# Start-up and mixer constant loads: moving four small DMAs from the ScalarE queue to the SP queue and regrouping the semaphores that guard them

A Trainium2 kernel in raw Bass, reviewed for correctness before it was run.

## The reference

~~~python
import math
import jax, jax.numpy as jnp
from jax import lax
import numpy as np
D_MODEL = 1024
BATCH = 1
SEQ = 256
DEPTH = 2
HEAD_DIM = 64
A_HEADS = D_MODEL // 256
A_VDIM = 2 * HEAD_DIM
A_QK_WIDTH = A_HEADS * 2 * HEAD_DIM
A_V_WIDTH = A_HEADS * A_VDIM
B_HEADS = D_MODEL // 128
B_WIDTH = B_HEADS * HEAD_DIM
IN_WIDTH = 2 * A_QK_WIDTH + A_V_WIDTH + 3 * B_WIDTH
MIX_WIDTH = A_V_WIDTH + B_WIDTH
D_FF = 2816
GRID_W = 64
NA_ROWS = 8
NA_COLS = 16
POOL_WINDOWS = (2, 4, 8, 16)
POOL_GROUPS = 4
POOL_GROUP_DIM = D_MODEL // POOL_GROUPS
ROPE_THETA = 10000.0
Q_BLOCK = 128
EPS = 1e-6
N_MOD = 9
N_EVEN = (DEPTH + 1) // 2
N_ODD = DEPTH // 2
NEG_INF = -1e30
kernel_name = "hybrid_diffattn_natten_pool_macaron_adaln"
def rmsnorm(x, g):
    xf = x.astype(jnp.float32)
    y = xf * lax.rsqrt(jnp.mean(xf * xf, axis=-1, keepdims=True) + EPS)
    return (y * g.astype(jnp.float32)).astype(x.dtype)
def modulate(h, shift, scale):
    return h * (1 + scale[:, None, :]) + shift[:, None, :]
def swiglu(h, w13, w2):
    a, b = jnp.split(h @ w13, 2, axis=-1)
    return (jax.nn.silu(a) * b) @ w2
def rope(x, pos):
    d = x.shape[-1]
    inv = ROPE_THETA ** (-jnp.arange(0, d, 2, dtype=jnp.float32) / d)
    ang = pos.astype(jnp.float32)[:, None] * inv[None, :]
    cos = jnp.cos(ang).astype(x.dtype)
    sin = jnp.sin(ang).astype(x.dtype)
    x1, x2 = x[..., : d // 2], x[..., d // 2:]
    return jnp.concatenate([x1 * cos - x2 * sin, x1 * sin + x2 * cos], axis=-1)
def diff_attention(q, k, v, qk_norm, lam_params, subln_g, lambda_init):
    B_, S, H, _, d = q.shape
    pos = jnp.arange(S)
    q = rope(rmsnorm(q, qk_norm[0]).transpose(0, 2, 3, 1, 4), pos)
    k = rope(rmsnorm(k, qk_norm[1]).transpose(0, 2, 3, 1, 4), pos)
    v = v.transpose(0, 2, 1, 3)
    lp = lam_params.astype(jnp.float32)
    lam = jnp.exp(jnp.sum(lp[0] * lp[1])) - jnp.exp(jnp.sum(lp[2] * lp[3])) + lambda_init
    scale = d ** -0.5
    nb = S // Q_BLOCK
    qb = q.reshape(B_, H, 2, nb, Q_BLOCK, d).transpose(3, 0, 1, 2, 4, 5)
    def block(qblk):
        s = jnp.einsum('bhmqd,bhmkd->bhmqk', qblk, k).astype(jnp.float32) * scale
        p = jax.nn.softmax(s, axis=-1)
        w = p[:, :, 0] - lam * p[:, :, 1]
        return jnp.einsum('bhqk,bhkv->bhqv', w.astype(v.dtype), v)
    o = lax.map(block, qb)
    o = o.transpose(1, 0, 3, 2, 4).reshape(B_, S, H, 2 * d)
    o = rmsnorm(o, subln_g) * (1.0 - lambda_init)
    return o.reshape(B_, S, H * 2 * d)
def neighbourhood_attention(q, k, v, qk_norm, rpb):
    B_, S, H, d = q.shape
    rows = S // GRID_W
    kr = min(NA_ROWS, rows)
    q = rmsnorm(q, qk_norm[0])
    k = rmsnorm(k, qk_norm[1])
    def to_grid(t):
        return t.reshape(B_, rows, GRID_W, H, d).transpose(1, 0, 3, 2, 4)
    qg, kg, vg = to_grid(q), to_grid(k), to_grid(v)
    col = jnp.arange(GRID_W)
    col_start = jnp.clip(col - NA_COLS // 2, 0, GRID_W - NA_COLS)
    col_in = (col[None, :] >= col_start[:, None]) & (col[None, :] < col_start[:, None] + NA_COLS)
    dc_idx = jnp.clip(col[None, :] - col[:, None] + NA_COLS - 1, 0, 2 * NA_COLS - 2)
    scale = d ** -0.5
    def row_block(args):
        qr, r = args
        rs = jnp.clip(r - kr // 2, 0, rows - kr)
        kb = lax.dynamic_slice_in_dim(kg, rs, kr, axis=0)
        vb = lax.dynamic_slice_in_dim(vg, rs, kr, axis=0)
        s = jnp.einsum('bhqd,rbhkd->bhqrk', qr, kb).astype(jnp.float32) * scale
        dr_idx = rs + jnp.arange(kr) - r + NA_ROWS - 1
        bias = rpb[:, dr_idx][:, :, dc_idx].transpose(0, 2, 1, 3)
        s = s + bias[None].astype(jnp.float32)
        s = jnp.where(col_in[:, None, :], s, NEG_INF)
        p = jax.nn.softmax(s.reshape(B_, H, GRID_W, kr * GRID_W), axis=-1)
        p = p.reshape(B_, H, GRID_W, kr, GRID_W).astype(vb.dtype)
        return jnp.einsum('bhqrk,rbhkd->bhqd', p, vb)
    o = lax.map(row_block, (qg, jnp.arange(rows)))
    return o.transpose(1, 0, 3, 2, 4).reshape(B_, S, H * d)
def even_mixer(h, w_in, w_out, a_qk_norm, a_lambda, a_subln, b_qk_norm, b_rpb, lambda_init):
    B_, S, _ = h.shape
    u = h @ w_in
    qa, ka, va, qb, kb, vb = jnp.split(u, 6, axis=-1)
    oa = diff_attention(qa.reshape(B_, S, A_HEADS, 2, HEAD_DIM),
                        ka.reshape(B_, S, A_HEADS, 2, HEAD_DIM),
                        va.reshape(B_, S, A_HEADS, A_VDIM),
                        a_qk_norm, a_lambda, a_subln, lambda_init)
    ob = neighbourhood_attention(qb.reshape(B_, S, B_HEADS, HEAD_DIM),
                                 kb.reshape(B_, S, B_HEADS, HEAD_DIM),
                                 vb.reshape(B_, S, B_HEADS, HEAD_DIM),
                                 b_qk_norm, b_rpb)
    return jnp.concatenate([oa, ob], axis=-1) @ w_out
def multiscale_pool(h, w_grp, b_grp, scale):
    B_, S, D = h.shape
    hf = h.astype(jnp.float32)
    cs = jnp.concatenate([jnp.zeros((B_, 1, D), jnp.float32), jnp.cumsum(hf, axis=1)], axis=1)
    t = jnp.arange(S)
    outs = []
    for g, w in enumerate(POOL_WINDOWS):
        lo = jnp.clip(t - w // 2, 0, S)
        hi = jnp.clip(t - w // 2 + w, 0, S)
        csg = cs[:, :, g * POOL_GROUP_DIM:(g + 1) * POOL_GROUP_DIM]
        seg = jnp.take(csg, hi, axis=1) - jnp.take(csg, lo, axis=1)
        outs.append(seg / (hi - lo).astype(jnp.float32)[None, :, None])
    pooled = jnp.concatenate(outs, axis=-1)
    y = (pooled - hf).astype(h.dtype).reshape(B_, S, POOL_GROUPS, POOL_GROUP_DIM)
    y = jnp.einsum('bsgi,gio->bsgo', y, w_grp).reshape(B_, S, D) + b_grp
    return y * scale
def setup_inputs(seed: int = 0) -> dict:
    key = jax.random.key(seed)
    ks = jax.random.split(key, 17)
    def nrm(k, shape, s):
        return jax.random.normal(k, shape, jnp.float32) * s
    return {
        "x": nrm(ks[0], (BATCH, SEQ, D_MODEL), 1.0),
        "c": nrm(ks[1], (BATCH, D_MODEL), 1.0),
        "ada_w": nrm(ks[2], (DEPTH, D_MODEL, N_MOD * D_MODEL), 0.02),
        "ada_b": nrm(ks[3], (DEPTH, N_MOD * D_MODEL), 0.02),
        "norm_g": 1.0 + nrm(ks[4], (DEPTH, 3, D_MODEL), 0.02),
        "ff_w13": nrm(ks[5], (DEPTH, 2, D_MODEL, 2 * D_FF), D_MODEL ** -0.5),
        "ff_w2": nrm(ks[6], (DEPTH, 2, D_FF, D_MODEL), D_FF ** -0.5),
        "w_in": nrm(ks[7], (N_EVEN, D_MODEL, IN_WIDTH), D_MODEL ** -0.5),
        "w_out": nrm(ks[8], (N_EVEN, MIX_WIDTH, D_MODEL), MIX_WIDTH ** -0.5),
        "a_qk_norm": 1.0 + nrm(ks[9], (N_EVEN, 2, HEAD_DIM), 0.02),
        "a_lambda": nrm(ks[10], (N_EVEN, 4, HEAD_DIM), 0.1),
        "a_subln": 1.0 + nrm(ks[11], (N_EVEN, A_VDIM), 0.02),
        "b_qk_norm": 1.0 + nrm(ks[12], (N_EVEN, 2, HEAD_DIM), 0.02),
        "b_rpb": nrm(ks[13], (N_EVEN, B_HEADS, 2 * NA_ROWS - 1, 2 * NA_COLS - 1), 0.1),
        "pool_w": nrm(ks[14], (N_ODD, POOL_GROUPS, POOL_GROUP_DIM, POOL_GROUP_DIM), POOL_GROUP_DIM ** -0.5),
        "pool_b": nrm(ks[15], (N_ODD, D_MODEL), 0.02),
        "pool_scale": 1.0 + nrm(ks[16], (N_ODD, D_MODEL), 0.1),
    }
def reference(x, c, ada_w, ada_b, norm_g, ff_w13, ff_w2, w_in, w_out, a_qk_norm, a_lambda,
              a_subln, b_qk_norm, b_rpb, pool_w, pool_b, pool_scale):
    B_, S, D = x.shape
    cond = jax.nn.silu(c)
    for layer in range(DEPTH):
        mod = (cond @ ada_w[layer] + ada_b[layer]).reshape(B_, N_MOD, D)
        sh1, sc1, g1, sh2, sc2, g2, sh3, sc3, g3 = [mod[:, i] for i in range(N_MOD)]
        h = modulate(rmsnorm(x, norm_g[layer, 0]), sh1, sc1)
        x = x + 0.5 * g1[:, None, :] * swiglu(h, ff_w13[layer, 0], ff_w2[layer, 0])
        h = modulate(rmsnorm(x, norm_g[layer, 1]), sh2, sc2)
        if layer % 2 == 0:
            e = layer // 2
            lambda_init = 0.8 - 0.6 * math.exp(-0.3 * layer)
            mix = even_mixer(h, w_in[e], w_out[e], a_qk_norm[e], a_lambda[e], a_subln[e],
                             b_qk_norm[e], b_rpb[e], lambda_init)
        else:
            o = layer // 2
            mix = multiscale_pool(h, pool_w[o], pool_b[o], pool_scale[o])
        x = x + g2[:, None, :] * mix
        h = modulate(rmsnorm(x, norm_g[layer, 2]), sh3, sc3)
        x = x + 0.5 * g3[:, None, :] * swiglu(h, ff_w13[layer, 1], ff_w2[layer, 1])
    return x
_drawn_inputs = setup_inputs
def setup_inputs(seed=0):
    import zlib
    import numpy as np
    out = dict(_drawn_inputs(seed))
    spreads = {}
    factors = {'norm_g': 5.25,
     'a_qk_norm': 8.0,
     'a_lambda': 4.857,
     'a_subln': 35.273,
     'b_qk_norm': 8.0,
     'b_rpb': 25.105,
     'pool_b': 54.131,
     'pool_scale': 3.188}
    for name, (base, spread) in spreads.items():
        noise = np.random.default_rng([zlib.crc32(name.encode()), seed]).standard_normal(out[name].shape)
        drawn = base * np.exp(spread * noise) if base else spread * noise
        out[name] = __import__('jax').numpy.asarray(drawn.astype(out[name].dtype))
    for name, factor in factors.items():
        out[name] = (out[name] * factor).astype(out[name].dtype)
    return out
~~~

## The kernel before

This version passed the check below.

Parts that the change does not touch are left out, as marked.

~~~python
import math
from contextlib import ExitStack
import numpy as np
import concourse.bass as bass
from concourse import mybir
P = 128
D = 1024
SEQ = 256
TT = SEQ // P
KT = D // P
DFF = 2816
NC = DFF // P
NMOD = 9
HD = 64
A_HEADS = 4
B_HEADS = 8
GRID_W = 64
ROWS = SEQ // GRID_W
NA_ROWS, NA_COLS = 8, 16
EPS = 1e-6
NEG = -1e30
LAM0 = 0.8 - 0.6 * math.exp(0.0)
SCALE = HD ** -0.5
WINDOWS = (2, 4, 8, 16)
F32 = mybir.dt.float32
F32R = mybir.dt.float32r
ACT = mybir.ActivationFunctionType
ALU = mybir.AluOpType
AX = mybir.AxisListType
FFN_PAIR = [0, 19, 30, 42]
WIN_PAIR, WOUT_PAIR, POOL_PAIR = 11, 17, 41
ADA_RING = 4
SUB_OF_FFN = [0, 2, 3, 5]
MIX_Y_BANK = (4, 2)
PAIRS = NC // 2
LAST = PAIRS - 1
VECTORS = (0, 1, 2, 3, 4, 6, 7, 5, 8, 9, 10, 15, 16, 11, 13, 12, 14, 17)
ADA_FIRST = [2, 8, 13, 17]
ADA_COUNT = [{2: 3, 3: 4, 4: 5, 5: 5, 6: 5, 7: 6, 8: 6, 9: 6}, {p: 5 for p in range(2, 10)},
             {p: 4 for p in range(2, 10)}, {2: 4, 3: 4}]
ACC_IN_XN = (1, 3, 5, 9, 11, 13, 15)
MOD_BANK = 6
ROW_TILES = (((5, 7), (1, 5, 7)), ((1, 5), (1, 3, 5)))
POOL_SHIFT, POOL_SCALE = 15, 14
ACOL_AT = (2, 4, 6, 8, 11, 10)
HLO = [0, 16, 40, 56, 72, 80]
HLO_MIX = 32
HHI = {0: 0, 1: 16, 2: 32, 3: 48, 5: 64}
HALVED = [(s, t) for s in range(1, 7) for t in range(TT)]
RS_AT = [0, 2, 9, 11, 13, 15]
POOL_BANK = [6, 7, 4, 5]
WIN_COLS = [0, 1, 3, 4, 2, 5]
WIN_SEGS = ("qa", "ka", "qb", "kb", "va", "vb")
PIECES = 2 * (FFN_PAIR[3] + PAIRS)
OWN_SLOTS, SLOTS = 4, 7
MIX_PIECES = range(2 * WIN_PAIR, 2 * FFN_PAIR[1])
POOL_PIECES = range(2 * POOL_PAIR, 2 * POOL_PAIR + 2)
RING_PIECES = range(2 * FFN_PAIR[3], 2 * FFN_PAIR[3] + 2)
BIAS_OVER = 2 * WOUT_PAIR - 1
ARENA_BUSY = [range(0, 4), range(18, 2 * FFN_PAIR[1]), range(76, 2 * FFN_PAIR[3])]
# ... lines 61 to 79 left out
SLOT, BEFORE = plan_slots()
# ... lines 81 to 139 left out
def mirrored(src):
    rows, (step, n) = src.ap[0], src.ap[1]
    return bass.AP(tensor=src.tensor, offset=src.offset + step * (GRID_W - 1),
                   ap=[rows, [step * GRID_W, n // GRID_W], [-step, GRID_W]])
def score_bank(u):
    if u < 2 * A_HEADS:
        return 6 + u % 2
    return (4 if u >= 2 * A_HEADS + 6 else 6) + u % 2
def row_bcast(src, n):
    return bass.AP(tensor=src.tensor, offset=src.offset, ap=[[0, P], [1, n]])
def build_program(nc, x_in, c_col, ada_w, ada_bT, norm_gT, ff_w13, ff_w2, w_in, w_out, a_qk_norm,
                  a_lambda, a_subln, b_qk_normT, b_rpb, pool_w, pool_b, pool_scale,
                  rope_cs, pool_avg, identity, exchange, out):
    ctx = ExitStack()
    with ctx:
        def sb(name, shape, dt=F32):
            return ctx.enter_context(nc.sbuf_tensor(name, shape, dt))
        def sem(name):
            return ctx.enter_context(nc.semaphore(name))
        def sb_with_alias(name, shape, alias, alias_shape, skip=0):
            at = (nc.sbuf_base + 31) // 32 * 32
            return sb(name, shape), nc.alloc_sbuf_tensor_at(alias, alias_shape, F32R, offset=at + 4 * skip)
        raw13, lo13 = sb_with_alias("raw13", [P, 4, 2048], "lo13", [P, 4, 2048])
        raw2, lo2_all = sb_with_alias("raw2", [P, 4, D], "lo2", [P, 4, D])
# ... lines 164 to 194 left out
        adab = sb("adab", [P, 2 * NMOD, KT])
        ngT = sb("ngT", [P, 6, KT])
        acol = sb("acol", [P, 6, KT])
        cond = sb("cond", [P, KT])
# ... lines 199 to 201 left out
        ones_r = sb("ones_r", [P, P], F32R)
        exch = sb("exch", [P, P])
        neg_half = sb("neg_half", [P, 32])
        ss = sb("ss", [P, 32])
        e_sq = sb("e_sq", [P, 2, 2 * A_HEADS])
        rstd = sb("rstd", [P, 48])
        q_rstd = rstd[:, 32:48].rearrange("p (t h) -> p h t", t=TT)
        gnorm = sb("gnorm", [P, 2, HD])
        bnorm = sb("bnorm", [P, 2])
        rope = arena[:, 5120:5248].rearrange("p (c t d) -> p c t d", c=2, t=TT)
        lamb = arena[:, 5248:5504].rearrange("p (a d) -> p a d", a=4)
        lo_01 = nc.alloc_sbuf_tensor_at("lo_01", [P, 2, 2048], F32R, offset=arena_at)
        row_r = nc.alloc_sbuf_tensor_at("row_r", [P, D], F32R, offset=arena_at + 4 * 8192)
        lo_2 = nc.alloc_sbuf_tensor_at("lo_2", [P, 2048], F32R, offset=arena_at + 4 * 6144)
        hi2_more = arena_r[:, 1024:3072].rearrange("p (q n) -> p q n", q=2)
        def hi2(Q):
# ... lines 218 to 220 left out
        def u_split(pair):
            return ((u_hi_own, u_lo_own), (arena_r[:, 0:512], arena_r[:, 512:1024]))[pair % 2]
        subln = sb("subln", [P, 1])
        lam = sb("lam", [P, 4])
        nmx = sb("nmx", [P, 16, TT])
        esum = sb("esum", [P, 16, TT])
        erec = sb("erec", [P, 16, TT])
        rope_g = sb("rope_g", [P, 2, TT, 2, HD])
        ps = ctx.enter_context(nc.psum_tensor("ps", [P, 8, 512], F32))
        first_ada = [ada[:, 2 * a:2 * a + 2, :].rearrange("p r (b n) -> p (r b) n", b=2) for a in range(2)]
# ... lines 231 to 245 left out
        def b_out(m):
            return ps[:, 2 + m, :].rearrange("p (t h d) -> p t h d", t=TT, d=HD)
        raw13_in = [sem(f"raw13_in{i}") for i in range(SLOTS + len(RING_PIECES))]
        raw2_in = [sem(f"raw2_in{i}") for i in range(4)]
# ... lines 250 to 265 left out
        h32_done, hhi_done, hlo_done = sem("h32_done"), sem("hhi_done"), sem("hlo_done")
        ident_in, adab_in = sem("ident_in"), sem("adab_in")
        small_in, x_in_sem, cond_done = sem("small_in"), sem("x_in_sem"), sem("cond_done")
        setup_done, half_set, bias_in, bias_done = sem("setup_done"), sem("half_set"), sem("bias_in"), sem("bias_done")
        lam_done, setup_step = sem("lam_done"), sem("setup_step")
# ... lines 271 to 318 left out
        def _(sp):
# ... lines 320 to 332 left out
            def load_piece(n):
                if n in RING_PIECES:
                    sp.wait_ge(ada_used, ada_count(16, KT - 1))
                elif BEFORE[n] >= 0:
                    sp.wait_ge(unit_used, BEFORE[n] + 1)
                if n in (BIAS_OVER + 5, BIAS_OVER + 6):
                    sp.wait_ge(biased, B_HEADS)
                src = piece_src(n)
                raw = unit_src(n)[0]
                if len(src.shape) == 4:
                    dst = raw.rearrange("p (h k c) -> p h k c", h=2, k=4)
                else:
                    dst = raw.rearrange("p (k c) -> p k c", k=4)
                sp.dma_start(dst, src).then_inc(raw13_in[SLOT[n]], 16)
            loaded = [4]
            def load_until(n):
                while loaded[0] < PIECES and BEFORE[loaded[0]] <= n:
                    load_piece(loaded[0])
                    loaded[0] += 1
            def load_w2(f, q):
                n = NC * f + q
                if n >= 4:
                    sp.wait_ge(w2_used, n - 3)
                sp.dma_start(raw2[:, n % 4, :], w2_v[f][:, q, :]).then_inc(raw2_in[n % 4], 16)
            def load_bias(t, half, rk):
                rq = 2 * t + half
                off = (rk - rq + NA_ROWS - 1) * (2 * NA_COLS - 1) + NA_COLS - GRID_W
                src = bass.AP(tensor=b_rpb.tensor, offset=off,
                              ap=[[1, GRID_W], [(2 * NA_ROWS - 1) * (2 * NA_COLS - 1), B_HEADS], [1, GRID_W]])
                sp.dma_start(bias[half * 64:half * 64 + 64, t, :, rk, :], src).then_inc(bias_in, 16)
            sp.dma_start(cond[:, :], c_col).then_inc(cond_done, 16)
            sp.dma_start(ident[:, :], identity).then_inc(ident_in, 16)
            def load_first(m):
                half, g, a = m // 4, m // 2 % 2, m % 2
                c0 = g * D + 512 * half
                sp.dma_start(first_ada[m], ada_v[0][:, 4 * a:4 * a + 4, c0:c0 + 512]).then_inc(first_in[m], 16)
            load_first(0)
            sp.dma_start(x[:, 0, :], x_v[:, 0, :]).then_inc(x_in_sem, 16)
            sp.dma_start(x[:, 1, :], x_v[:, 1, :]).then_inc(x_in_sem, 16)
            load_first(1)
            load_first(2)
            load_first(3)
            load_piece(0)
            load_first(4)
            load_first(5)
            load_piece(1)
            load_first(6)
            load_first(7)
            sp.wait_ge(first_used, tiles_summed(0, 1, len(sum_tiles(0, 1))))
            sp.wait_ge(first_rows, rows_done(0, 1))
            load_piece(2)
            load_w2(0, 0)
            load_w2(0, 1)
            load_piece(3)
            load_w2(0, 2)
            load_w2(0, 3)
            sp.wait_ge(first_used, tiles_summed(1, 1, len(sum_tiles(1, 1))))
            sp.wait_ge(first_rows, rows_done(1, 1))
            for f in range(4):
                for p in range(PAIRS):
                    load_until(2 * (FFN_PAIR[f] + p) + 1)
                    if (f, p) == (0, 1):
                        sp.wait_ge(hlo_done, HLO[0] + 16)
                        sp.dma_start(rope[:, :, :, :], rope_cs).then_inc(rope_in, 16)
                        sp.dma_start(lamb[:, :, :].rearrange("p a b -> p (a b)"), row_bcast(a_lambda, 4 * HD)
                                     ).then_inc(rope_in, 16)
                    if (f, p) == (1, 0):
                        sp.wait_ge(tp_fill, tp_head(3))
                    if 2 * p + 2 < NC:
                        if f or p:
                            load_w2(f, 2 * p + 2)
                            load_w2(f, 2 * p + 3)
                    elif f < 3:
                        load_w2(f + 1, 0)
                        load_w2(f + 1, 1)
                    if f == 0 and p >= PAIRS - 2:
                        sp.wait_ge(unit_used, last_in((4, 5), MIX_PIECES[0]) + 1)
                        for i in range(2 * ROWS):
                            load_bias(p - PAIRS + 2, i // ROWS, i % ROWS)
                if f == 0:
                    for n in MIX_PIECES:
                        load_until(n)
                if f == 2:
                    for n in POOL_PIECES:
                        load_until(n)
            sp.wait_ge(x_done, 2 * 5 + 1)
            sp.dma_start(out_v[:, 0, :], x[:, 0, :]).then_inc(out_sem, 16)
            sp.wait_ge(x_half, x_half_count(6, 1))
            sp.dma_start(out_v[:, 1, 0:512], x[:, 1, 0:512]).then_inc(out_sem, 16)
            sp.wait_ge(x_done, 2 * 5 + 2)
            sp.dma_start(out_v[:, 1, 512:D], x[:, 1, 512:D]).then_inc(out_sem, 16)
            sp.wait_ge(out_sem, 48)
        @block.gpsimd
        def _(pool):
            def ada_vector(g, first=0, last=KT):
                layer, v = divmod(VECTORS[g], NMOD)
                for j in range(first, last):
                    n = KT * g + j
                    if n >= 2 * KT + ADA_RING:
                        pool.wait_ge(ada_used, ada_count(*divmod(n - ADA_RING, KT)))
                    elif n == 2 * KT:
                        pool.wait_ge(first_used, tiles_summed(1, 1, len(sum_tiles(1, 1))))
                        pool.wait_ge(first_rows, rows_done(1, 1))
                    pool.dma_start(ada[:, j % ADA_RING, :], ada_v[layer][:, j, v * D:(v + 1) * D]
                                   ).then_inc(ada_in[j % ADA_RING], 16)
            nc.gpsimd.memset(neg_half[:, :], -0.5).then_inc(half_set, 1)
            def rms(width, wait_sem, wait_at, cols, tmp_at, plus, to):
                pool.wait_ge(wait_sem, wait_at)
                if width == 1:
                    nc.gpsimd.tensor_scalar(rstd[:, to], ss[:, cols], plus, EPS, ALU.add, ALU.add
                                            ).then_inc(rstd_tmp, 1)
                else:
                    nc.gpsimd.tensor_scalar(rstd[:, to], ss[:, cols], 1.0 / width, EPS, ALU.mult, ALU.add
                                            ).then_inc(rstd_tmp, 1)
                pool.wait_ge(rstd_tmp, tmp_at)
                nc.gpsimd.tensor_tensor(rstd[:, to], rstd[:, to], neg_half[:, cols], ALU.pow
                                        ).then_inc(rstd_done, 1)
            rms_n = [0]
            def next_rms(width, wait_sem, wait_at, cols, plus=0.0, to=None):
# ... lines 452 to 478 left out
            def qk_rms(n):
                cols = slice(16 * (n % 2), 16 * (n % 2) + 16)
                next_rms(HD, qred_done, n + 1, cols, to=None if n else slice(32, 48))
            qk_rms(0)
            ada_vector(7, ADA_RING, ADA_RING + 2)
# ... lines 484 to 509 left out
            for n, src in enumerate((pool_b, pool_scale)):
                if n == 0:
                    pool.wait_ge(x_done, 2 * TT)
                    pool.wait_ge(unit_used, last_in((SLOTS - 1,), POOL_PIECES[0]) + 1)
                pool.dma_start(v_sb[:, n, :], row_bcast(src, D)).then_inc(pool_in, 16)
            pool.wait_ge(unit_used, last_in((SLOTS - 2,), POOL_PIECES[0]) + 1)
            pool.dma_start(avg[:, :, :, :], pool_avg).then_inc(avg_in, 16)
# ... lines 517 to 521 left out
        def _(act):
# ... lines 523 to 620 left out
            def ffn(f):
# ... lines 622 to 635 left out
                        split_hi(n0 + 2 * p + 2)
                    if gated:
                        gate_copy(gate_of(g), 0, spare_bank(f, p) + 1)
                    if row is not None:
                        row_copy(row, 0, spare_bank(f, p) + 1)
                    split_hi(n0 + 2 * p + 3)
                    w2_high(Q0 + 2 * p)
                    if gated:
                        gate_copy(gate_of(g), 1, spare_bank(f, p) + 1)
                    if row is not None:
                        row_copy(row, 1, spare_bank(f, p) + 1)
                    g = sum_in_pair(f, p + 1)
                    if g is not None and is_split(g):
                        sum_high(g)
                    for g in range(2, len(VECTORS)):
                        if g != 7 and is_row(g) and first_pair(g) == (f, p + 1):
                            gate_start(g)
                    if (f, p) == (2, LAST - 2):
                        scale_diagonals()
                s = SUB_OF_FFN[f] + 1
                silu(f, LAST - 1)
                if f < 3:
                    split_hi(n0 + 2 * PAIRS)
                w2_high(Q0 + NC - 3)
                if f == 2:
                    pool_gate_high()
                u_high(f, LAST - 1)
                w2_high(Q0 + NC - 2)
                silu_tile(f, 0)
                w2_high(Q0 + NC - 1)
                u_high_tile(f, 0)
                if f < 3:
                    split_hi(n0 + 2 * PAIRS + 1)
                    norm_squares(s, 0, 0)
                    norm_squares(s, 0, 1)
                if f == 2:
                    split_hi(RING_PIECES[0])
                silu_tile(f, 1)
                if f < 2:
                    norm_out(s, 0, 0, 4)
                u_high_tile(f, 1)
                if f < 2:
                    norm_out(s, 0, 4, 8)
                if f == 2:
                    split_hi(RING_PIECES[1])
                if f < 3:
                    norm_squares(s, 1, 0)
                    norm_squares(s, 1, 1)
                if f == 2:
                    for half in range(2):
                        gate_copy(4, half, half)
            act.dma_start(adab[:, :, :], ada_bT).then_inc(adab_in, 16)
            act.dma_start(exch[:, :], exchange).then_inc(small_in, 16)
            act.dma_start(ngT[:, :, :], norm_gT).then_inc(small_in, 16)
            act.dma_start(gnorm[:, :, :].rearrange("p a b -> p (a b)"), row_bcast(a_qk_norm, 2 * HD)
                          ).then_inc(small_in, 16)
            act.dma_start(bnorm[:, :], b_qk_normT).then_inc(small_in, 16)
            act.dma_start(subln[:, :], bass.AP(tensor=a_subln.tensor, offset=a_subln.offset, ap=[[1, P], [1, 1]])
                          ).then_inc(small_in, 16)
            act.wait_ge(cond_done, 16)
            nc.scalar.activation(cond[:, :], cond[:, :], ACT.Silu).then_inc(cond_done, 1)
            act.wait_ge(adab_in, 16)
            act.wait_ge(ident_in, 16)
            norm_squares(0, 0)
            norm_squares(0, 1)
            split_hi(0)
            norm_out(0, 0, 0, 4)
            norm_out(0, 1, 0, 4)
            split_hi(1)
            split_hi(2)
            norm_out(0, 0, 4, 8)
            norm_out(0, 1, 4, 8)
            ffn(0)
            split_hi(2 * WIN_PAIR + 2)
            norm_out(1, 1)
            def win_evac(w, tiles=range(TT)):
                seg = WIN_SEGS[w]
                for t in tiles:
                    if seg[0] == "v":
                        c0 = 512 if seg == "vb" else 0
                        dst = v_sb[:, t, c0:c0 + 512]
                    else:
                        dst = qk_of(w)[:, t, :]
                    if t == 0:
                        act.wait_ge(seg_ps, w + 1)
                    else:
                        act.wait_ge(unit_used, 2 * WIN_PAIR + 2 * w + 2)
                    nc.scalar.activation(dst, ps[:, 4 + t, :], ACT.Copy).then_inc(win_out, 1)
            tp = [0]
            def tp_evac(dst, scale=1.0, mirror=False):
                tp[0] += 1
                act.wait_ge(tp_fill, tp[0])
                src = ps[:, (tp[0] - 1) % 2, :]
                if mirror:
                    src, dst = mirrored(src), dst.rearrange("p (g n) -> p g n", n=GRID_W)
                nc.scalar.activation(dst, src, ACT.Copy, scale=scale).then_inc(tp_out, 1)
            def qk_evac(ab, part):
                if ab == 1 and part == 0:
                    act.wait_ge(bnorm_done, 1)
                dst = (qkT, qkTb)[ab]
                for b in (2 * part, 2 * part + 1):
                    tp_evac(dst[:, 2 * b:2 * b + 2, :].rearrange("p b n -> p (b n)"),
                            1.0 if ab == 0 else bnorm[:, part:part + 1], mirror=ab == 1 and part == 0)
            def squares(n):
                act.wait_ge(win_out, 2 * n + 2)
                if n:
                    act.wait_ge(qred_done, n)
                nc.scalar.activation(gate[:, :].rearrange("p (t n) -> p t n", t=TT), qk_of(n), ACT.Square
                                     ).then_inc(sq_done, 1)
            def exps(u):
                act.wait_ge(nmx_done, u + 1)
                if u >= 4 and u < 2 * A_HEADS:
                    act.wait_ge(tp_fill, slot_free(u))
                for t in range(TT):
# ... lines 750 to 768 left out
            def a_output(m):
                act.wait_ge(mixa_ps, m + 1)
                nc.scalar.activation(hT_hi[:, 2 * m:2 * m + 2, :].rearrange("p j n -> p (j n)"), ps[:, 6 + m, :],
                                     ACT.Copy, scale=subln[:, 0:1]).then_inc(mixa_hi, 1)
            def b_output(m):
                tp[0] += 1
# ... lines 775 to 866 left out
        def _(dve):
            V = nc.vector
# ... lines 869 to 948 left out
            def first_acol(half):
                c = slice(4 * half, 4 * half + 4)
                dve.wait_ge(mod_done if half else half_cols, 2)
                V.scalar_tensor_tensor(acol[:, 0, c], modc[:, 1, c], 1.0, ngT[:, 0, c], ALU.add, ALU.mult
                                       ).then_inc(acol_done if half else half_acol, 1)
            def sum_low(g):
# ... lines 955 to 968 left out
            def make_acol(s):
                g = NMOD * (s // 3) + 3 * (s % 3)
                dve.wait_ge(mod_done, ACOL_AT[s])
                V.scalar_tensor_tensor(acol[:, s, :], modc[:, g + 1, :], 1.0, ngT[:, s, :], ALU.add, ALU.mult
                                       ).then_inc(acol_done, 1)
            def residual(s, t, sem_, at, part=None):
# ... lines 975 to 1074 left out
                if f < 3:
                    split_lo(nxt)
                w2_low(Q0 + NC - 3)
                if f == 2:
                    pool_scale_bias()
                    make_acol(5)
                    identity_less()
                    dve.wait_ge(gate_hi, 1)
                    V.tensor_tensor(acc_r[:, :], acc_of(16), row_r[:, :].bitcast(F32), ALU.subtract).then_inc(gate_lo, 1)
                u_low(f, LAST - 1)
                w2_low(Q0 + NC - 2)
                u_mul_tile(f, 0)
                w2_low(Q0 + NC - 1)
                u_low_tile(f, 0)
                if f < 2:
                    mod_half(g, 0, spare_bank(f, LAST) + 1)
                if f < 2:
                    make_acol(s)
                residual(s, 0, y0_half, s, part=0)
                residual(s, 0, y0_done, s, part=1)
                if f < 3:
                    split_lo(nxt + 1)
                if f < 2:
                    norm_scale(s, 0)
                elif f == 2:
                    pool_scaled(0)
                    pool_shifted(0)
                u_mul_tile(f, 1)
                if f < 2:
                    mod_half(g, 1, spare_bank(f, LAST) + 1)
                    norm_split(s, 0, ((0, 2), (2, 2)))
                elif f == 2:
                    split_lo(RING_PIECES[0], 0)
                u_low_tile(f, 1)
                if f < 2:
                    norm_split(s, 0, ((4, 4),))
                elif f == 2:
                    split_lo(RING_PIECES[0], 1)
                residual(s, 1, y1_half, f + 1, part=0)
                residual(s, 1, w2_used, NC * (f + 1), part=1)
                if f == 2:
                    for part in range(2):
                        pool_scaled(1, part)
                    for part in range(2):
                        pool_shifted(1, part)
                    split_lo(RING_PIECES[1], 0)
                elif f < 3:
                    norm_scale(s, 1)
                if f < 2:
                    norm_split(s, 1)
            def mixer_setup():
                dve.wait_ge(rope_in, 32)
                V.tensor_scalar(bnorm[:, 0:1], bnorm[:, 0:1], SCALE, None, ALU.mult).then_inc(bnorm_done, 1)
                V.tensor_scalar(gnorm[:, 0, :], gnorm[:, 0, :], SCALE, None, ALU.mult).then_inc(setup_step, 1)
                dve.wait_ge(setup_step, 1)
                for cs in range(2):
                    for t in range(TT):
                        V.tensor_tensor(rope_g[:, cs, t, :, :].rearrange("p q (h d) -> p (q h) d", d=32),
                                        gnorm[:, :, :].rearrange("p q (h d) -> p (q h) d", d=32),
                                        rope[:, cs, t, :].unsqueeze(1).to_broadcast([P, 4, 32]), ALU.mult
                                        ).then_inc(setup_step, 1)
                V.tensor_scalar(subln[:, 0:1], subln[:, 0:1], 1.0 - LAM0, None, ALU.mult).then_inc(setup_step, 1)
                V.tensor_tensor(lamb[:, 0:4:2, :], lamb[:, 0:4:2, :], lamb[:, 1:4:2, :], ALU.mult).then_inc(setup_step, 1)
                dve.wait_ge(setup_step, 7)
                V.tensor_reduce(lam[:, 0:2], lamb[:, 0:4:2, :], AX.X, ALU.add).then_inc(lam_done, 1)
            V.memset(ones[:, :], 1.0).then_inc(setup_done, 1)
            dve.wait_ge(setup_done, 1)
            V.tensor_copy(ones_r[:, :], ones[:, :]).then_inc(setup_done, 1)
            dve.wait_ge(cond_done, 17)
            for j in sum_tiles(0, 0):
                first_tile(0, 0, j)
                if j == 3:
                    norm_scale(0, 0)
                    norm_scale(0, 1)
            add_row(0, 0)
            for j in sum_tiles(0, 1):
                first_tile(0, 1, j)
            add_row(0, 1)
            dve.wait_ge(adab_in, 16)
            dve.wait_ge(small_in, 16 * 5)
            first_columns(0, 0)
            first_columns(0, 1)
            first_acol(0)
            first_tile(1, 0, sum_tiles(1, 0)[0])
            for t in range(TT):
                norm_split(0, t, ((0, 2), (2, 2)))
            split_lo(0)
            for j in sum_tiles(1, 0)[1:]:
                first_tile(1, 0, j)
            split_lo(1)
            add_row(1, 0)
            for j in sum_tiles(1, 1):
                first_tile(1, 1, j)
            add_row(1, 1)
            first_columns(1, 0)
            first_columns(1, 1)
            first_acol(1)
            split_lo(2, 0)
            for t in range(TT):
                norm_split(0, t, ((4, 2), (6, 2)))
            split_lo(2, 1)
            ffn(0)
            def qk_sums(n):
                dve.wait_ge(sq_done, n + 1)
                V.tensor_reduce(ss[:, 16 * (n % 2):16 * (n % 2) + 16], gate[:, :].rearrange("p (g d) -> p g d", d=HD),
                                AX.X, ALU.add).then_inc(qred_done, 1)
            def qk_scale(n):
                if n == 1:
                    dve.wait_ge(qk_step, 6)
                dve.wait_ge(rstd_done, RS_AT[1] + 2 + n + 1)
                rs = rstd[:, 16 * (n % 2):16 * (n % 2) + 16].rearrange("p (t h) -> p t h", t=TT)
                qk = qk_of(n).rearrange("p t (h d) -> p t h d", d=HD)
                V.tensor_tensor(qk, qk, rs.unsqueeze(3).to_broadcast([P, TT, 8, HD]), ALU.mult
                                ).then_inc(qk_done, 1 if n >= 2 else 2)
            def qk_tables(n, cs):
                dve.wait_ge(win_out, 2 * n + 2)
                V.tensor_tensor(mix[:, cs, :].rearrange("p (t h d) -> p t h d", t=TT, d=HD),
                                qk_of(n).rearrange("p t (h d) -> p t h d", d=HD),
                                rope_g[:, cs, :, n, :].unsqueeze(2).to_broadcast([P, TT, 8, HD]), ALU.mult
                                ).then_inc(qk_step, 1)
            def qk_rotate(n):
                dve.wait_ge(qk_step, 2 * n + 2)
                dve.wait_ge(sq_done, n + 1)
                qk = qk_of(n).rearrange("p t (h d) -> p t h d", d=HD)
                xc, xs = (mix[:, cs, :].rearrange("p (t h d) -> p t h d", t=TT, d=HD) for cs in range(2))
                rotated = qk_step if n else qk_done
                V.tensor_tensor(qk[:, :, :, 0:32], xc[:, :, :, 0:32], xs[:, :, :, 32:64], ALU.subtract
                                ).then_inc(rotated, 1)
                V.tensor_tensor(qk[:, :, :, 32:64], xs[:, :, :, 0:32], xc[:, :, :, 32:64], ALU.add
                                ).then_inc(rotated, 1)
            def row_max(h):
                for u in (2 * h, 2 * h + 1):
# ... lines 1207 to 1251 left out
            def a_low(m):
                dve.wait_ge(mixa_hi, m + 1)
                hi, lo = (v[:, 2 * m:2 * m + 2, :].rearrange("p j n -> p (j n)") for v in (hT_hi, hT_lo))
                V.scalar_tensor_tensor(lo, ps[:, 6 + m, :], subln[:, 0:1], hi.bitcast(F32), ALU.mult, ALU.subtract
                                       ).then_inc(hlo_done, 2)
            def b_scale(m):
# ... lines 1258 to 1261 left out
                dve.wait_ge(pv_done, A_HEADS + 4 * m + 4)
                V.tensor_tensor(mix[:, :, 512 + m * 256:768 + m * 256].rearrange("p t (h d) -> p t h d", d=HD), b_out(m),
                                erec[:, u:u + 4, :].rearrange("p h t -> p t h").unsqueeze(3
                                                                                          ).to_broadcast([P, TT, 4, HD]),
                                ALU.mult).then_inc(mixb, 1)
            def b_low(m):
# ... lines 1268 to 1358 left out
            ffn(3)
        @block.tensor
        def _(pe):
            mm = nc.tensor.matmul
            def norm_transpose(s, t, first=0, last=KT):
                pe.wait_ge(xn_done, 2 * s + t + 1)
                for j in range(first, last):
                    c0 = (j % 4) * P
                    ins = nc.tensor.transpose(ps[:, norm_bank(s, t) + j // 4, c0:c0 + P], xn[:, t, j * P:(j + 1) * P],
                                              ident[:, :])
                    if j % 4 == 3:
# ... lines 1370 to 1441 left out
            def u_transpose(f, p, tiles=range(TT)):
                z, last = pair_bank(f, p), p == LAST
                pe.wait_ge(u_done, u_done_count(f, p + 1 + (tiles[0] if last else 0)))
                for t in tiles:
                    for q in range(2):
                        dst = ps[:, z + t, q * P:(q + 1) * P] if last else ps[:, z, q * 256 + t * P:q * 256 + t * P + P]
                        ins = nc.tensor.transpose(dst, u_buf[:, t, q * P:(q + 1) * P], ident[:, :])
                ins.then_inc(uT_done, 1)
            def w2_halves(f, t, half_done, done):
# ... lines 1451 to 1486 left out
            def mod_half(g, half, bank):
                if g >= 2:
                    pe.wait_ge(ada_used, ada_count(g, KT - 1))
                for j in range(4):
                    c0 = (4 * half + j) * P
                    ins = nc.tensor.transpose(ps[:, bank, j * P:(j + 1) * P], acc_of(g)[:, c0:c0 + P], ident[:, :])
                ins.then_inc(mod_ps, 1)
            def first_row(half, g, tiles):
# ... lines 1495 to 1660 left out
            def qk_transpose(ab, part):
                pe.wait_ge(qk_done, 5 + part if ab else 2 * part + 2)
                for b2 in (2 * part, 2 * part + 1):
                    bank = tp_bank()
                    for b in range(2):
                        for t in range(TT):
                            blk = 2 * b2 + b
                            ins = nc.tensor.transpose(ps[:, bank, b * 256 + t * P:b * 256 + t * P + P],
                                                      qk_of(2 * ab + part)[:, t, blk % 4 * P:blk % 4 * P + P], ident[:, :])
                    ins.then_inc(tp_fill, 1)
# ... lines 1671 to 1694 left out
            def weights_transpose(k):
# ... lines 1696 to 1703 left out
                for kt in range(2):
                    for t in range(TT):
                        ins = nc.tensor.transpose(ps[:, bank, kt * 256 + t * P:kt * 256 + t * P + P],
                                                  src[:, t, kt * P:(kt + 1) * P], ident[:, :])
                ins.then_inc(tp_fill, 1)
            def values(k):
# ... lines 1710 to 1716 left out
                for t in range(TT):
                    if k < A_HEADS:
                        dst, v0, n = a_out(k // 2)[:, t, k % 2, :], k * P, P
                    else:
                        b = k - A_HEADS
                        dst, v0, n = b_out(b // 4)[:, t, b % 4, :], 512 + b * HD, HD
                    for kt in range(2):
                        ins = mm(dst, w[:, kt, t * P:(t + 1) * P], v_sb[:, kt, v0:v0 + n], start=kt == 0, stop=kt == 1)
                ins.then_inc(pv_done, 1)
            def a_transpose(m):
                pe.wait_ge(omul_done, 2)
                pe.wait_ge(biased, 6)
                for h in range(2):
                    for t in range(TT):
                        ins = nc.tensor.transpose(ps[:, 6 + m, h * 256 + t * P:h * 256 + t * P + P],
                                                  mix[:, t, (2 * m + h) * P:(2 * m + h + 1) * P], ident[:, :])
                ins.then_inc(mixa_ps, 1)
            def b_transpose(m):
                pe.wait_ge(mixb, m + 1)
                bank = tp_bank()
                for j in range(2):
                    for t in range(TT):
                        c0 = 512 + (2 * m + j) * P
                        ins = nc.tensor.transpose(ps[:, bank, j * 256 + t * P:j * 256 + t * P + P],
                                                  mix[:, t, c0:c0 + P], ident[:, :])
                ins.then_inc(tp_fill, 1)
# ... lines 1743 to 1859 left out
def kernel(**inputs):
# ... lines 1861 to 1866 left out
    a["b_qk_norm"] = np.ascontiguousarray(np.tile(a["b_qk_norm"][0].T, (2, 1)))
    inv = np.float32(10000.0) ** (-np.arange(0, HD, 2, dtype=np.float32) / np.float32(HD))
    ang = np.arange(SEQ, dtype=np.float32)[:, None] * inv[None, :]
    table = np.stack([np.cos(ang), np.sin(ang)]).astype(np.float32)
    a["rope_cs"] = np.ascontiguousarray(table.reshape(2, TT, P, HD // 2).transpose(2, 0, 1, 3))
    t = np.arange(SEQ)
    avg = []
# ... lines 1874 to 1878 left out
    a["identity"] = np.eye(P, dtype=np.float32)
    a["exchange"] = np.ascontiguousarray(a["identity"].reshape(P, 2, P // 2)[:, :, ::-1].reshape(P, P))
    nc = bacc.Bacc("TRN2", target_bir_lowering=False, num_devices=1)
    order = ["x", "c", "ada_w", "ada_b", "norm_g", "ff_w13", "ff_w2", "w_in", "w_out", "a_qk_norm",
             "a_lambda", "a_subln", "b_qk_norm", "b_rpb", "pool_w", "pool_b", "pool_scale",
             "rope_cs", "pool_avg", "identity", "exchange"]
    arrays, args = {}, []
    for name in order:
        arrays[f"in_{name}"] = a[name]
        args.append(nc.dram_tensor(f"in_{name}", a[name].shape, mybir.dt.from_np(a[name].dtype),
                                   kind="ExternalInput").ap())
    out = nc.dram_tensor("out_dram", (1, SEQ, D), F32, kind="ExternalOutput").ap()
    build_program(nc, *args, out)
# ... lines 1892 to 1894 left out
~~~

## The change

The change shortens the queue of small loads at the start of the kernel. Only `adab` and `ngT`, which the first modulation columns need, stay on the ScalarE queue, and both now count on `adab_in`. The exchange matrix and the three mixer norm vectors are loaded later by SP, next to `rope` and `lamb` in pair (0, 1), and count on `small_in`. The first VectorE columns then wait only for what they use, and `mixer_setup` waits for the mixer constants.

~~~diff
--- before.py
+++ after.py
@@ -395,8 +395,14 @@
                         sp.wait_ge(hlo_done, HLO[0] + 16)
                         sp.dma_start(rope[:, :, :, :], rope_cs).then_inc(rope_in, 16)
                         sp.dma_start(lamb[:, :, :].rearrange("p a b -> p (a b)"), row_bcast(a_lambda, 4 * HD)
                                      ).then_inc(rope_in, 16)
+                        sp.dma_start(exch[:, :], exchange).then_inc(small_in, 16)
+                        sp.dma_start(gnorm[:, :, :].rearrange("p a b -> p (a b)"), row_bcast(a_qk_norm, 2 * HD)
+                                     ).then_inc(small_in, 16)
+                        sp.dma_start(bnorm[:, :], b_qk_normT).then_inc(small_in, 16)
+                        sp.dma_start(subln[:, :], bass.AP(tensor=a_subln.tensor, offset=a_subln.offset,
+                                                          ap=[[1, P], [1, 1]])).then_inc(small_in, 16)
                     if (f, p) == (1, 0):
                         sp.wait_ge(tp_fill, tp_head(3))
                     if 2 * p + 2 < NC:
                         if f or p:
@@ -684,18 +690,12 @@
                 if f == 2:
                     for half in range(2):
                         gate_copy(4, half, half)
             act.dma_start(adab[:, :, :], ada_bT).then_inc(adab_in, 16)
-            act.dma_start(exch[:, :], exchange).then_inc(small_in, 16)
-            act.dma_start(ngT[:, :, :], norm_gT).then_inc(small_in, 16)
-            act.dma_start(gnorm[:, :, :].rearrange("p a b -> p (a b)"), row_bcast(a_qk_norm, 2 * HD)
-                          ).then_inc(small_in, 16)
-            act.dma_start(bnorm[:, :], b_qk_normT).then_inc(small_in, 16)
-            act.dma_start(subln[:, :], bass.AP(tensor=a_subln.tensor, offset=a_subln.offset, ap=[[1, P], [1, 1]])
-                          ).then_inc(small_in, 16)
+            act.dma_start(ngT[:, :, :], norm_gT).then_inc(adab_in, 16)
             act.wait_ge(cond_done, 16)
             nc.scalar.activation(cond[:, :], cond[:, :], ACT.Silu).then_inc(cond_done, 1)
-            act.wait_ge(adab_in, 16)
+            act.wait_ge(adab_in, 32)
             act.wait_ge(ident_in, 16)
             norm_squares(0, 0)
             norm_squares(0, 1)
             split_hi(0)
@@ -1123,8 +1123,9 @@
                 if f < 2:
                     norm_split(s, 1)
             def mixer_setup():
                 dve.wait_ge(rope_in, 32)
+                dve.wait_ge(small_in, 16 * 4)
                 V.tensor_scalar(bnorm[:, 0:1], bnorm[:, 0:1], SCALE, None, ALU.mult).then_inc(bnorm_done, 1)
                 V.tensor_scalar(gnorm[:, 0, :], gnorm[:, 0, :], SCALE, None, ALU.mult).then_inc(setup_step, 1)
                 dve.wait_ge(setup_step, 1)
                 for cs in range(2):
@@ -1149,10 +1150,9 @@
             add_row(0, 0)
             for j in sum_tiles(0, 1):
                 first_tile(0, 1, j)
             add_row(0, 1)
-            dve.wait_ge(adab_in, 16)
-            dve.wait_ge(small_in, 16 * 5)
+            dve.wait_ge(adab_in, 32)
             first_columns(0, 0)
             first_columns(0, 1)
             first_acol(0)
             first_tile(1, 0, sum_tiles(1, 0)[0])
~~~

## The check

The check is the build for the chip, then a run in the instruction-level simulator with its race detector on. The run must end, and the outputs must be finite and agree with the reference within bounds. The ways it can end:

A. it passes
B. a data race: two accesses to the same memory (SBUF, PSUM or DRAM) that nothing orders, a PSUM bank conflict among them
C. a semaphore race: a wait that different increments can meet, or an increment or clear that is not ordered with a wait and can change what the wait sees
D. deadlock or hang: instructions wait on each other for ever, whether the build finds the cycle, the simulator stops, or the run times out
E. NaN or inf turns up in an output or on the way
F. wrong values: finite, but they differ from the reference by more than the check allows
G. a read of memory that was never written or still holds another tile's data, or an access out of bounds
H. the build refuses the kernel: no space, an operand or instruction that the hardware rules do not allow, or a check of the builder such as low-precision accumulation
I. the chip stops the program with an error

## The review, before the run

**Counts.** `adab_in` now receives two DMAs of 16, for `adab` and `ngT`, both from ScalarE. The two waits shown, `act.wait_ge(adab_in, 32)` and the VectorE `dve.wait_ge(adab_in, 32)`, ask for the full total. No wait sits at 16, where part of one load could stand in for part of the other.

`small_in` now receives four DMAs, `exch`, `gnorm`, `bnorm` and `subln`, which makes 64. `dve.wait_ge(small_in, 16 * 4)` asks for exactly 64. The block runs once, under `(f, p) == (0, 1)`. The old wait for 80 is gone, and it would have been unreachable. The Trainium skill's DMA page warns that intermediate values of a shared DMA semaphore prove nothing; both semaphores are used only at their totals.

**Deadlock.** The new SP loads sit directly behind the `rope` and `lamb` DMAs and add no SP wait. The gate before them, `sp.wait_ge(hlo_done, HLO[0] + 16)`, asks for 16 and was already there. `mixer_setup` already waited for `rope_in` at 32, so it already depended on SP reaching this place. The new wait adds only completion of four more transfers issued there.

VectorE must not need `small_in` earlier. Its start-up path (`first_columns`, `first_acol`, the first `norm_split`s) now waits only for `adab_in`. Those steps do not depend on SP's (0, 1) block, so no cycle appears. ScalarE waits for `adab_in` after issuing both DMAs itself.

**ngT.** The readers shown are `first_acol` and `make_acol`, both on VectorE and after the wait for 32. Safe.

**gnorm.** It is read and scaled only in `mixer_setup`, behind the new wait. Row 1, which VectorE does not write, is read by the `rope_g` products on the same engine. Safe.

**bnorm.** VectorE scales column 0 after the wait and increments `bnorm_done`. ScalarE runs `act.wait_ge(bnorm_done, 1)` in `qk_evac(1, 0)`. Column 1 is written only by the DMA, but VectorE had passed `small_in` at 64 before that increment. `qk_evac(1, 1)` is therefore covered if it follows part 0 in ScalarE order, as the query-then-key layout suggests.

**subln.** VectorE overwrites it in `mixer_setup`, now behind the load. The later readers, `a_output` and `a_low`, needed that VectorE write ordered before them in the passing version. The same path now covers the DMA.

**exch.** This deserves the least trust. No reader appears in the code shown; the visible transposes use `ident`. The old early wait ordered it before almost all work, while now only `mixer_setup` does. The matrix reverses blocks of 64, which fits only the mirrored neighbourhood-attention path.

That path's `qk_transpose(1, ...)` waits for `qk_done` at 5 or 6. Those increments come from VectorE work that follows `qk_tables`, which needs the `rope_g` built in `mixer_setup`. A reader in that path is ordered. A reader outside it, if nothing orders it behind the load, would be a race, and an unseen wait for `small_in` at 80 would hang. Nothing in the visible code points to either.

**Buffer reuse.** The four destinations are separate `sb` allocations, not slices of `arena` as `rope` and `lamb` are. The visible aliases are placed at the arena or over the raw buffers. Landing later therefore meets no earlier tenant.

**Build and numerics.** SP uses the same source and destination patterns that ScalarE used, with no cast, and the skill's DMA page puts both queues on HWDGE. The names are in the enclosing scope. Shapes and values are unchanged, so numerics are unchanged once ordering holds.

Chances: A 89%, B 4%, C 1%, D 3%, E 0.5%, F 0.5%, G 1.5%, H 0.4%, I 0.1%.

Forecast: A.

## The result

The version passed the check. It also gave the right result on a Trainium2 chip.

## Which parts matter

Each of these was run through the same check:

- the change without its part at lines 399 to 399 (from `if (f, p) == (1, 0):`) of the kernel before: deadlocked ("DeadlockException: Deadlock detected! / simulate(): machine quiescent with 49 timeline(s) still parked — deadlock: /   core 0 I-1017: parked on SemWait { wait: SyncWait { sync_type: semaphore, id: 115, ant_name: Some("uT_done"), wait_mode: sem_ge_imm, wait_value: Some(8), wait_reg: None }, receive_overhead_ns: 4 }")
- the change without its part at lines 688 to 697 (from `act.dma_start(exch[:, :], exchange).then_inc(small_in, 16)`) of the kernel before: deadlocked ("DeadlockException: Deadlock detected! / simulate(): machine quiescent with 40 timeline(s) still parked — deadlock: /   core 0 I-2092: parked on SemWait { wait: SyncWait { sync_type: semaphore, id: 166, ant_name: Some("adab_in"), wait_mode: sem_ge_imm, wait_value: Some(32), wait_reg: None }, receive_overhead_ns: 11 }")
- the change without its part at lines 1153 to 1154 (from `dve.wait_ge(adab_in, 16)`) of the kernel before: deadlocked ("DeadlockException: Deadlock detected! / simulate(): machine quiescent with 40 timeline(s) still parked — deadlock: /   core 0 I-2089: parked on SemWait { wait: SyncWait { sync_type: semaphore, id: 167, ant_name: Some("small_in"), wait_mode: sem_ge_imm, wait_value: Some(80), wait_reg: None }, receive_overhead_ns: 11 }")

## Why

The change holds because each semaphore is waited on at its full total, and because `mixer_setup`, which as far as readers are shown is the first to need the late loads, already depended on the same place in SP.

**`adab_in`.** Two DMAs on the ScalarE queue, `adab` and `ngT`, give 16 each, so the total is 32. ScalarE's wait and VectorE's `dve.wait_ge(adab_in, 32)` both ask for all of it.

The run without the ScalarE part shows how tightly the count is tied. There `ngT` still counts on `small_in`, so `adab_in` ends at 16. ScalarE, earlier in the flow, issues `adab` and passes its old wait at 16. VectorE then reaches its wait for 32, and no second 16 ever comes. The tool reports a waiter parked on `adab_in` with `wait_value: Some(32)`. It does not name the engine, but VectorE's is the only `adab_in` wait at 32 shown for that version.

**`small_in`.** Four SP DMAs give 64, and `dve.wait_ge(small_in, 16 * 4)` asks for 64. In the run without the VectorE start-up part, VectorE still meets `dve.wait_ge(small_in, 16 * 5)` after `add_row(0, 1)`, before `first_columns(0, 0)`, the first `norm_split` and `ffn(0)`. Only 64 can ever be posted, so the wait for 80 cannot end, and the tool shows exactly that wait.

Placement matters as well as the number. SP issues the four loads in trip (0, 1), behind `sp.wait_ge(hlo_done, HLO[0] + 16)`. If the increments that meet it come from VectorE's `norm_split`, whose body is left out, then even a start-up wait for 64 would close a cycle: VectorE before its splits, SP behind them. Not run.

**`mixer_setup`.** It already waited for `rope_in` at 32, and the `rope` and `lamb` DMAs stand directly before the new loads in SP. The added wait therefore needs only four more completions from the same place.

In the run without the SP part, `small_in` stays at 0, and VectorE can never pass the wait in `mixer_setup`. The tool prints one of 49 parked timelines, a wait for `uT_done` at 8, which is a consequence further along. PE posts `uT_done` in `u_transpose`, behind `u_done`. If each call of the first FFN adds one and nothing else does, the eighth belongs to p = 7, which would put the call of `mixer_setup` inside `ffn(0)`. The call site and the engine that waits on `uT_done` are in left-out lines, so this chain is inferred.

**The data.** The wait in `mixer_setup` stands before the in-place scaling of `bnorm`, `gnorm` and `subln`. Without it, `rope_in` alone would say nothing about the four later DMAs. Leaving out that one line was not run. `ngT` is read behind the wait for 32. The destinations are separate `sb` allocations, and no earlier use of them is shown, so landing later disturbs nothing visible.

**What is not settled.** No reader of `exch` is shown. The check passed with its race detector on, so no race on it was reported. The run without the VectorE start-up part also left VectorE's `adab_in` wait at 16, but that run deadlocked on `small_in`; the wait at 16 was not run on its own. Whether the change saves time is not shown.

## On a chip

The version also gave the right result on a Trainium2 chip, so agreement there is shown and not only predicted. One right run does not cover every DMA timing: the skill's DMA page says DMAs are not ordered by sharing a queue and may complete out of order, so safety on other runs rests on the full-total waits in the code and on every reader being ordered behind one.

## The review in hindsight

The forecast was right. The deciding step was the comparison of totals, "both semaphores are used only at their totals", together with the remark that `mixer_setup` "already waited for `rope_in` at 32, so it already depended on SP reaching this place". The three runs with a part left out bear out the first: each one removes a supplier or keeps an old wait, and each hangs. The second is read from the code, and the pass agrees with it. The remark that the old wait for 80 "would have been unreachable" is exactly what the third of them shows.

One step was thin. "The gate before them ... asks for 16 and was already there" does not ask who posts `hlo_done`. Who posts it decides whether the start-up path could wait for any of the moved loads at all, whatever the number. The conclusion stands, because that path no longer waits for `small_in`.

The doubt about `exch` was fair and kept small. The pass answers it without showing a reader.

## What to carry to other kernels

When loads move between queues and semaphores, recount each touched semaphore from both ends: every increment that remains against every wait that remains. All three runs with one part left out ended in deadlock, so supplier and waiter must change together. The wait a deadlock message prints can lie far from the missing increment, as `uT_done` did here, so look for the semaphore whose supply was removed. Where several DMAs in flight together share one semaphore, wait only for the full sum, since intermediate values do not tell which bytes have landed.
